# A change to a kernel

A Trainium2 kernel in raw Bass. Each change is traced through the code before it is run; then its result is given, and at the end why.

## The inputs

From the reference program:

~~~python
D_MODEL = 1024
BATCH = 1
SEQ = 1024
DEPTH = 1
N_META = 16
GRID_W = 64
HEAD_DIM = 64
N_Q_HEADS = 8
N_KV_HEADS = 2
GQA_GROUP = N_Q_HEADS // N_KV_HEADS
ATTN_WIDTH = N_Q_HEADS * HEAD_DIM
KV_WIDTH = N_KV_HEADS * HEAD_DIM
FOURIER_GROUPS = 8
FOURIER_GROUP_DIM = 64
FOURIER_WIDTH = FOURIER_GROUPS * FOURIER_GROUP_DIM
MIX_WIDTH = FOURIER_WIDTH + ATTN_WIDTH
IN_WIDTH = 2 * FOURIER_WIDTH + ATTN_WIDTH + 2 * KV_WIDTH + ATTN_WIDTH
SPLIT_POINTS = (FOURIER_WIDTH, 2 * FOURIER_WIDTH, 2 * FOURIER_WIDTH + ATTN_WIDTH,
                2 * FOURIER_WIDTH + ATTN_WIDTH + KV_WIDTH,
                2 * FOURIER_WIDTH + ATTN_WIDTH + 2 * KV_WIDTH)
Q_BLOCK = 128
ROPE_THETA = 10000.0
AXIS_ROT_DIM = HEAD_DIM // 2
AXIS_N_FREQ = AXIS_ROT_DIM // 2
EPS = 1e-6
ATT_HEADS = 8
ATT_WIDTH = ATT_HEADS * HEAD_DIM
CONV_GROUPS = 8
CONV_WIDTH = D_MODEL - ATT_WIDTH
CONV_K = 3
FFN_CONV_K = 3
D_FF = 2816
RMS_EPS = 1e-6
_drawn_inputs = setup_inputs
def setup_inputs(seed=0):
    out = dict(first_inputs(seed))
    for name, value in second_inputs(seed + 1).items():
        if name != "x":
            out[name + "_2"] = value
    return out
def setup_inputs(seed=0):
    import zlib
    import numpy as np
    out = dict(_drawn_inputs(seed))
    spreads = {}
    factors = {'b_fmix': 4.271, 'q_norm_g': 8.0, 'k_norm_g': 8.0}
    for name, (base, spread) in spreads.items():
        noise = np.random.default_rng([zlib.crc32(name.encode()), seed]).standard_normal(out[name].shape)
        drawn = base * np.exp(spread * noise) if base else spread * noise
        out[name] = __import__('jax').numpy.asarray(drawn.astype(out[name].dtype))
    for name, factor in factors.items():
        out[name] = (out[name] * factor).astype(out[name].dtype)
    return out
~~~

## The kernel

This version passes the check below. Parts that the changes do not touch are left out, as marked.

~~~python
from contextlib import ExitStack
import concourse.bass as bass
import numpy as np
from concourse import mybir
F32 = mybir.dt.float32
F32R = mybir.dt.float32r
ALU = mybir.AluOpType
ACT = mybir.ActivationFunctionType
AX = mybir.AxisListType.X
P = 128
D = 1024
KT = D // P
N_TOK = 1024
TT = N_TOK // P
META = 16
POS = N_TOK + META
# ... lines 17 to 21 left out
FW = 512
# ... lines 23 to 135 left out
MIX = mix_units()
# ... lines 137 to 185 left out
HT = FT // 2
STEPS_DOWN = 7 * HT
D1, D5, D6, D2, D7, D3, D4 = range(7)
# ... lines 189 to 198 left out
def f_low(q):
    if q < 4:
        return "t_lo", SUMS + q + 1
    if q < HT:
        return "up_lo", OPERANDS + 5 + 2 * (q - 4)
    return "t_lo", SUMS + 4 + q - HT + 1
# ... lines 205 to 213 left out
X2_IN = X1_IN + 8 * TT
SEMS = """
rows_in0 rows_in1 rows_in2 rows_in3 rows_in4 rows_in5 rows_in6 rows_in7 rows_in8
# ... lines 217 to 228 left out
dn_mm dn_sq dn_w_lo up_c up_s up_g up_f f_out f_stored
""".split()
def two_block_kernel(nc, a, const, scratch, out):
    ctx = ExitStack()
    with ctx:
        S = {name: ctx.enter_context(nc.semaphore(name)) for name in SEMS}
        TM = tm_signals()
        base = (nc.sbuf_base + 63) // 64 * 64
        def at(name, shape, first, dt=F32):
            size = int(np.prod(shape[1:]))
            assert first + size <= TOP, (name, first + size, TOP)
            return nc.alloc_sbuf_tensor_at(name, shape, dt, offset=base + 4 * first)
# ... lines 241 to 261 left out
        R1 = A0
# ... lines 263 to 265 left out
        for block_uses, first in (((N_A1,), R2 + 9216), ((N_A2, N_A4), R2 + 10240)):
            xn = at(f"xn{block_uses[0]}", [P, 2, D], first)
            for use in block_uses:
                XN[use] = xn
        GB = at("gain", [P, D], R2 + 12288)
        GROW = at("gain_rows", [KT, P], c1)
        GCOL = at("gain_columns", [P, KT], c1 + P)
        XALL = at("x_tiles", [P, KTILES, D], R2)
# ... lines 274 to 283 left out
        JUNK0 = at("junk0", [P, D], R2 + 20224)
# ... lines 285 to 287 left out
        CHA = at("channel_a", [P, 2, HALF], R1 + 16640)
        FEVEN = at("fold_even", [P, FOLDS], R1 + 16640)
        FT1 = at("f_out", [P, 4, N_TOK], R2 + 15824)
        A1 = at("u", [P, 2, KT, POS], R1, F32R)
# ... lines 292 to 296 left out
        GE = at("gate_e", [P, 2, N_TOK], R2 + 3584)
        KV = at("k_v", [P, KTILES, PAIR], R2 + 5632)
        QS = at("q_stack", [P, HEADS, N_TOK], R2, F32R)
# ... lines 300 to 308 left out
        GE2 = at("gate_e2", [P, 2, N_TOK], T0 + 2088)
# ... lines 310 to 313 left out
        PT = at("probs_t", [P, 2, TT, 4 * P], R1, F32R)
        PTM = at("probs_t_meta", [P, 4 * P], T0 + 4648, F32R)
        GE3 = at("gate_e3", [P, N_TOK], T0 + 5168)
        MIXA = at("mixed_a", [P, 2, 4, N_TOK], R1 + 9216, F32R)
        MFR = at("mixed_f_raw", [P, 4, N_TOK], R2)
        MIXF = at("mixed_f", [P, 2, 4, N_TOK], R1, F32R)
        H = at("h", [P, TT, D], R2)
        XR = at("x_again", [P, 2, FW], R2 + 13312)
        GF = at("final_gain", [P, D], R2 + 14336)
        JUNK = at("junk", [P, D], R2 + 15360)
        A2 = at("h2", [P, 2, KT, N_TOK], R1, F32R)
        B = R1 + 16384
        QS2 = [at(f"q2_stack{i}", [P, N_TOK], B + 1024 * i, F32R) for i in range(2)]
        KHH2 = [at(f"k2_hi_hi{i}", [P, N_TOK], B + 2048 + 1024 * i, F32R) for i in range(2)]
        KLL2 = [at(f"k2_lo_lo{i}", [P, N_TOK], B + 4096 + 1024 * i, F32R) for i in range(2)]
        ZL = at("softplus_part", [P, 2, N_TOK], B + 6144)
        ZS = at("softplus", [P, 3, N_TOK], B + 8192)
        WT = at("stick_w_t", [P, 2, TT, 2 * P], B + 11264, F32R)
        VH = at("v2_split", [P, TT, 2, 2, DH], B + 15360, F32R)
        VR = at("v2", [P, TT, FW], B + 17408)
        AT = at("att_out", [P, 2, PAIR], B + 21504)
        GT = at("gate_out", [P, 2, FW], B + 22016)
        PROD = at("cc_cx", [P, N_TOK + 2], c1)
        CY = at("conv_y", [P, N_TOK], c1 + 1032)
        CAUSALR = at("causal_raw", [P, P], c1 + 2056)
        ONE = at("one", [P, 2], c0 + 416)
        CTR = at("conv_raw", [P, 4, N_TOK], B)
        CTC = (at("conv_hi", [P, 4, N_TOK], B + 4096, F32R), at("conv_lo", [P, 4, N_TOK], B, F32R))
        ATR = at("att_raw", [P, 4, N_TOK], B + 17408)
        ATC = (at("att_hi", [P, 4, N_TOK], B + 8192, F32R), at("att_lo", [P, 4, N_TOK], B + 17408, F32R))
        GLD = at("merge_gates", [P, 2, 2, N_TOK], B + 12288)
        MT = at("merged", [P, 2, N_TOK], c1)
        MR = at("merged_split", [P, 2, KT, N_TOK], R1, F32R)
        Y = at("mix_out", [P, TT, D], R2)
        GP = at("post_gain", [P, D], R2 + 13312)
        JUNK2 = at("junk2", [P, D], R2 + 14336)
        XRR = at("x1_again", [P, 2, D], R2 + 15360)
        SIDE = at("w_side", [P, 2, 2, SLOT], R2 + 17408, F32R)
        UB = at("up_buf", [P, 2, N_TOK], c1)
        A4 = at("ffn_in", [P, 2, KT, N_TOK], R1, F32R)
        TSUM = at("ffn_in_sums", [P, 4, 2, 4, FW], R1 + 16384, F32R)
        TRAW = at("ffn_in_sums_raw", [P, 4, 2, 4, FW], R1 + 16384)
        FFS = at("ffn_mid", [P, 2, N_TOK], R2 + 15360)
        RAW2 = at("w_raw", [P, 2, WCH], R2 + 17408)
        WSUM = at("w_sums", [P, 3, QUARTER], R2 + 17408 + 2 * WCH)
        PART = at("product", [P, 2, KT, 2, FW], R1)
        Y2 = at("ffn_out", [P, TT, D], R1)
        FSUMS = at("ffn_mid_sums", [P, HT, FW], R1 + 8192)
        GL = at("last_gain", [P, D], R1 + 13824)
        JUNK3 = at("junk3", [P, FW], R1 + 14848)
        WT2 = at("w_down_sums", [P, HT, FW], R1 + 16384)
# ... lines 365 to 370 stand in the diff
            return PB[:, 2 * d:2 * d + 2, :].rearrange("p b n -> p (b n)")
        def pair_tiles(d):
            return PB[:, 2 * d:2 * d + 2, :].rearrange("p b (k n) -> p (b k) n", n=P)
        def tm_bank(n):
            return 4 + (n + 2 + (n >= T_Q)) % 4
        def turned_k(u):
            return PB[0:DH, u % 2, 0:PAIR].rearrange("p (g n) -> p g n", n=P)
        def slot(c):
            return WR[:, c % 4, 0, :], WR[:, c % 4, 1, :]
        def plain(r):
            return r.bitcast(F32)
        def raw_operand(m, o):
            if o in (S2, S3, S4):
                return WSUM[:, (S2, S3, S4).index(o), :]
            chunk = int(o in (S1, A22))
            first = QUARTER * int(o in (A12, A22))
            return (RAW2[:, chunk, first:first + QUARTER] if m % 2 else WS[:, chunk, first:first + QUARTER])
        def fast_slot(o):
            r, first = (C_UP + 4 + o // 2) % 4, QUARTER * (o % 2)
            return WR[:, r, 0, first:first + QUARTER], WR[:, r, 1, first:first + QUARTER]
        def moved(o, x):
            k, h = {A11: (0, 0), A12: (1, 0), S4: (1, 1)}.get(o, (None, None))
            if k is None:
                return TSUM[:, {S1: 0, S2: 1, S3: 2, A22: 3}[o], x, :, :]
            return A4[:, x, 4 * k:4 * k + 4, FW * h:FW * h + FW]
        def quadrants(m):
            b = 4 * ((m + 1) % 2)
            return {(0, 0): b, (0, 1): b + 1, (1, 0): b + 2, (1, 1): b + 3}
        def part_copy(m, i):
            return PART[:, m % 2, i, 1, :]
        def fast_tile(m, g):
            return pair(2 * ((m + 1) % 2) + g)
        def tokens_of(u):
            return (META + P * u, P) if u < TT else (0, META)
        def pair_place(p):
            r = DH * (p // 4 % 2)
            return slice(r, r + DH), slice(PAIR * (p % 4), PAIR * (p % 4) + PAIR), p % 4
# ... lines 408 to 418 left out
        def w_source(eng, q):
            n, i = divmod(q, HT)
            if n in (D5, D6, D7, D4):
                eng.wait_ge(S["up_sum"], w_summed(q, D2 if n == D4 else n))
# ... lines 423 to 454 left out
        scratch = dict(scratch)
        for name, shape in (("gates", (2, D, N_TOK)), ("att", (512, N_TOK)), ("conv", (512, N_TOK)), ("ffn_mid", (FF, N_TOK))):
            scratch[name] = nc.dram_tensor(f"scratch_{name}", shape, F32, kind="Internal").ap()
# ... lines 458 to 473 left out
        def _(sp):
# ... lines 475 to 478 left out
            for n, c in enumerate(ORDER):
                if c == 2:
                    small_loads(sp)
                if c == C_BR:
# ... lines 483 to 486 left out
                    for f in range(3):
                        sp.dma_start(ATR[:, f, :], scratch["att"][P * f:P * f + P, :]).then_inc(S["as_in"], 16)
                if c == C_BR + 1:
                    sp.wait_ge(S["z_mm"], STEPS)
                    sp.wait_ge(S["cv_st"], 64)
                    for f in range(4):
                        sp.dma_start(CTR[:, f, :], scratch["conv"][P * f:P * f + P, :]).then_inc(S["ct_in"], 16)
# ... lines 494 to 526 left out
            def store_mid(f):
                sp.wait_ge(S["up_f"], f + 2)
                sp.dma_start(scratch["ffn_mid"][P * f:P * f + P, :], FFS[:, f % 2, :]).then_inc(S[f"spill{f % 2}"], 16)
            down = a["w_down_2"][0]
            def load_f(q):
# ... lines 532 to 536 left out
                else:
                    sem, value = f_low(q - 4)
                    sp.wait_ge(S[sem], value)
                for x, (h, g) in enumerate(F_BLOCKS[n]):
                    j = i + HT * g
                    sp.wait_ge(S[f"spill{j % 2}"], GATES_OUT + 16 * (j // 2 + 1))
                    sp.dma_start(down_raw(q)[:, FW * x:FW * x + FW], scratch["ffn_mid"][P * j:P * j + P, FW * h:FW * h + FW])\
                        .then_inc(S[f"rows_in{q % 4}"], 16)
            def load_w(q):
                n, i = divmod(q, HT)
                if q < HT:
                    sp.wait_ge(S["up_used"], fast_done(FAST - 1, S1 if q < 8 else S2))
                if q == HT:
                    sp.wait_ge(S["up_lo"], OPERANDS)
                if q >= 4:
                    sem, value = w_low(q - 4)
                    sp.wait_ge(S[sem], value)
                for x, (g, h) in enumerate(W_BLOCKS[n]):
                    j = i + HT * g
                    dst = WT2[:, i, :] if n == D1 else WRL[:, q % 4, FW * x:FW * x + FW]
                    sp.dma_start(dst, down[P * j:P * j + P, FW * h:FW * h + FW]).then_inc(S[f"rows_in{4 + q % 4}"], 16)
            load_pair(0)
            load_pair(1)
            store_mid(0)
            load_pair(2)
            store_mid(1)
            for m in range(3, FAST):
                load_pair(m)
                store_mid(m - 1)
            load_f(0)
            load_f(1)
            store_mid(FT - 3)
            for q in range(4):
                load_w(q)
            store_mid(FT - 2)
            load_f(2)
            load_f(3)
            for q in range(4, 8):
                load_f(q)
                load_w(q)
            store_mid(FT - 1)
# ... lines 578 to 583 stand in the diff
                pool.wait_ge(S[f"w_staged{s}"], staged)
                if free is not None:
                    pool.wait_ge(S[used], free)
                w = width - 8
                pool.tensor_tensor(hi[:, w:width], WS[:, s, w:width], ZERO[:, :], ALU.add)
                pool.tensor_scalar(hi[:, 0:w], WS[:, s, 0:w], 1.0, 0.0, ALU.mult, ALU.add).then_inc(S["w_hi"], 1)
                pool.wait_ge(S["w_hi"], c + 1)
                pool.tensor_tensor(lo[:, 0:width], WS[:, s, 0:width], plain(hi[:, 0:width]),
                                   ALU.subtract).then_inc(S["w_split"], 1)
            pool.memset(ONE[:, 1:2], 1.0).then_inc(S["zero_set"], 1)
            pool.memset(ZERO[:, :], 0.0).then_inc(S["zero_set"], 1)
            pool.wait_ge(S["zero_set"], 2)
            peeled = C_KV + 4
            staged = [0, 0]
            for c in range(peeled):
                staged[c % 2] += 16 * len(w_dram[c][1])
                if c == C_FIN:
                    pool.wait_ge(S["v_chain"], REFINE * 3)
                elif c == C_DFT:
                    pool.wait_ge(S["fold_sum"], 2)
                elif c == C_DFT + 2:
                    pool.wait_ge(S["fold_sum"], 8)
                split(c, c % 2, *slot(c), w_dram[c][0], staged[c % 2], c - 3 if c >= 4 else None)
            pool.wait_ge(S["tm_free"], T_KV)
            pool.memset(plain(VV[:, TT, :, :]), 0.0).then_inc(S["vv_set"], 1)
            pool.memset(plain(VV[:, 0:TT, :, DH:2 * DH]), 1.0).then_inc(S["vv_set"], 1)
            pool.wait_ge(S["vv_set"], 2)
            pool.memset(plain(VV[0:META, TT, :, DH:2 * DH]), 1.0).then_inc(S["vv_set"], 1)
            pool.memset(plain(VV[META_LO:META_LO + META, TT, :, DH:2 * DH]), 1.0).then_inc(S["vv_set"], 1)
            pool.wait_ge(S["vv_set"], 4)
            def run(c_from, c_to, parts):
                whole = (c_to - c_from) // 4 * 4
                if whole:
                    with pool.Fori(0, whole // 4) as i:
                        for k in range(4):
                            c = c_from + k
# ... lines 620 to 628 left out
            def gated(p):
# ... lines 630 to 633 left out
                pool.tensor_tensor(OT[row, buf, :], OT[row, buf, :], AG[row, b % 2, PAIR * (p % 2):PAIR * (p % 2) + PAIR],
                                   ALU.mult).then_inc(S["o_out"], 1)
# ... lines 636 to 643 left out
            for i in range(STEPS):
                t = slice(P * (i % 4), P * (i % 4) + P)
# ... lines 646 to 650 left out
                pool.tensor_scalar(PTM[META_VLO:META_VLO + META, t], plain(PTM[0:META, t]), 1.0, 0.0,
                                   ALU.mult, ALU.add).then_inc(S["pt_meta"], 1)
# ... lines 653 to 678 left out
            def weight_sums(m):
# ... lines 680 to 688 left out
                pool.tensor_tensor(a21, a21, a22, ALU.add).then_inc(S["up_sum"], 1)
# ... lines 690 to 715 left out
        def _(pe):
# ... lines 717 to 1031 left out
            def mix(count):
                nonlocal at_unit, at_matmul
                for _ in range(count):
# ... lines 1035 to 1038 left out
                    if m == 0 and at_unit:
                        sem, value = mix_free(at_unit - 1, h)
                        pe.wait_ge(S[sem], value)
# ... lines 1042 to 1201 left out
            def down_tile(q, t):
                n, i = divmod(q, HT)
                bank = (0 if n in (D5, D2, D3) else 4) + t
                if i == 0:
# ... lines 1206 to 1211 left out
                    else:
                        pe.wait_ge(S["up_whole"], PARTS + {D7: 0, D3: 4, D4: 8}[n] + t + 1)
# ... lines 1214 to 1217 left out
            def down_operands(q):
                for sem, value in (f_low(q), w_low(q)):
                    pe.wait_ge(S[sem], value)
# ... lines 1221 to 1235 left out
        def _(act):
# ... lines 1237 to 1256 left out
            def guess_pair(s):
                if s == 0 or s == TT:
                    guess(P, s if s == 0 else 7 + s, 1, 1.0 / D, False)
                elif s < TT:
                    guess(P, s, 2, 1.0 / D, False, 7)
            def ready(n):
                name, value = TM[n]
                act.wait_ge(S[name], value)
# ... lines 1265 to 1277 left out
            def first_guess(group):
                guess(tokens_of(group[0])[1], group[0], len(group), 1.0 / D, False)
            def first_hi(t):
                first, rows = tokens_of(t)
                n = N_A1 + FIRST_TILES.index(t)
                for ks in (slice(0, 4), slice(4, KT)) if t < 2 else (slice(0, KT),):
# ... lines 1284 to 1293 left out
            def folded_hi(f):
                cols = slice(P * f, P * f + P)
                for h in range(2):
                    act.wait_ge(S["ft_mm"], 3 * f + h + 1)
                    act.activation(FC[:, 0, h, :, cols], PB[:, folded_bank(f, h), :].rearrange("p (i n) -> p i n", n=P),
# ... lines 1299 to 1302 left out
                act.activation(FCT[0:REST, :, cols], rest, ACT.Copy).then_inc(S["fc_hi"], 1)
                act.activation(FCT[REST_HI:REST_HI + REST, :, cols], rest, ACT.Copy).then_inc(S["fc_rest"], 1)
# ... lines 1305 to 1398 left out
            for f in range(4):
# ... lines 1400 to 1403 left out
                if f:
                    act.wait_ge(S["gate_out"], f)
                    act.dma_start(scratch["mixed_f"][P * (f - 1):P * f, :], FT1[:, f - 1, :]).then_inc(S["gate_stored"], 16)
            load_tables()
            act.wait_ge(S["gate_out"], 4)
            act.dma_start(scratch["mixed_f"][3 * P:4 * P, :], FT1[:, 3, :]).then_inc(S["f_gate_last"], 16)
# ... lines 1410 to 1438 left out
            def store_a_gate(f):
                act.wait_ge(S["fm_free"], U_AGATE + f + 1)
                act.dma_start(scratch["a_gate"][P * f:P * f + P, :], GE2[:, f % 2, :]).then_inc(S["gate_stored"], 16)
# ... lines 1442 to 1449 left out
            def load_a_gate(b):
# ... lines 1451 to 1454 left out
                act.dma_start(AG[r:r + DH, b % 2, :], scratch["a_gate"][DH * h:DH * h + DH, FW * c:FW * c + FW])\
# ... lines 1456 to 1481 left out
            for i in range(HEADS * TT):
# ... lines 1483 to 1488 left out
                if i == 5:
                    act.wait_ge(S["fm_free"], U_AGATE + 4)
                    act.dma_start(scratch["a_gate"][3 * P:4 * P, :], GE3[:, :]).then_inc(S["gate3_stored"], 16)
# ... lines 1492 to 1507 left out
                if i == HEADS * TT // 2 + 2:
                    act.dma_start(MFR[:, :, :], scratch["mixed_f"].rearrange("(k p) n -> p k n", p=P)).then_inc(S["mf_in"], 16)
# ... lines 1510 to 1523 left out
            def load_residual(m):
                c, u = divmod(m, TT)
                act.dma_start(XR[:, m % 2, :], a["x"][0, P * u:P * u + P, FW * c:FW * c + FW]).then_inc(S[f"res_in{m % 2}"], 16)
# ... lines 1527 to 1531 left out
            def hi_of_tile(n, dst, t):
                for ks in (slice(0, 4), slice(4, KT)) if n == N_A4 + TT - 1 else (slice(0, KT),):
# ... lines 1534 to 1540 left out
            for s in range(TT + LAG):
# ... lines 1542 to 1546 left out
                if 1 <= s <= TT:
                    t = s - 1
                    act.wait_ge(S["x1_out"], t + 1)
                    act.dma_start(scratch["x1"][P * t:P * t + P, :], H[:, t, :]).then_inc(S["x1_stored"], 16)
# ... lines 1551 to 1564 left out
            def stack_hi(u, h):
                kind, cols = MIX[u][0], slice(FW * h, FW * h + FW)
                mix_ready(act, u, h)
                for x in range(2):
                    r = DH * x
                    if kind == "q":
                        act.activation(QS2[x][r:r + DH, cols], mix_bank(h)[r:r + DH, :], ACT.Copy,
                                       scale=DH ** -0.5).then_inc(S["st_a"], 1)
                    else:
                        for q in (r, DH - r):
                            act.activation(KHH2[x][q:q + DH, cols], mix_bank(h)[r:r + DH, :],
# ... lines 1576 to 1594 left out
            def x1_rows(t):
                return scratch["x1"][P * t:P * t + P, :]
# ... lines 1597 to 1608 left out
            def send():
                while unsent:
# ... lines 1611 to 1613 left out
                    act.dma_start(scratch["gates"][g, P * f:P * f + P, FW * h:FW * h + FW], GT[:, n % 2, :])\
# ... lines 1615 to 1634 left out
            def store_attended(p):
                row = slice(DH * (p // 4 % 2), DH * (p // 4 % 2) + DH)
                first, col = DH * (p // 4), P * (stick_tile(2 * p) // 2 * 2)
                act.wait_ge(S["at_out"], p + 1)
                act.dma_start(scratch["att"][first:first + DH, col:col + PAIR], AT[row, p % 2, :])\
                   .then_inc(S[f"at_st{p % 2}"], 16)
            def store_conv(f):
                act.wait_ge(S["mix_v"], 4 * f + 4)
                act.dma_start(scratch["conv"][P * f:P * f + P, :], CY[:, :]).then_inc(S["cv_st"], 16)
            def load_gates(f):
                for g in range(2):
                    act.dma_start(GLD[:, f % 2, g, :], scratch["gates"][g, P * f:P * f + P, :]).then_inc(S[f"gate_in{f % 2}"], 16)
# ... lines 1647 to 1649 left out
            def split_hi(raw, hi, f, loaded, value, done):
                act.wait_ge(S[loaded], value)
# ... lines 1652 to 1691 left out
            act.dma_start(ATR[:, 3, :], scratch["att"][P * 3:P * 4, :]).then_inc(S["as_in"], 16)
# ... lines 1693 to 1717 left out
            def load_x1(t):
                act.dma_start(XRR[:, t % 2, :], x1_rows(t)).then_inc(S[f"res_in{t % 2}"], 16)
# ... lines 1720 to 1724 left out
            for s in range(TT + LAG):
# ... lines 1726 to 1732 left out
                if 1 <= s <= TT:
                    t = s - 1
                    act.wait_ge(S["x2_out"], t + 1)
                    act.dma_start(scratch["x2"][P * t:P * t + P, :], Y[:, t, :]).then_inc(S["x2_stored"], 16)
# ... lines 1737 to 1789 left out
            classic_first(0, 1)
            sum_hi(1, 1)
            for o in range(4):
                operand_hi(0, o)
            gelu(0)
            sum_hi(2, 2)
            classic_first(1, 0)
            for m in range(FAST):
                for o in range(7):
                    if o in (A11, S1, S2, S3):
                        product_copy(m, o)
                    if m == 0 and o == A11:
                        operand_hi(0, S3)
                        operand_hi(0, S4)
                        operand_hi(0, A22)
                        classic_first(1, 1)
                    if m == 0 and o == S2:
                        sum_hi(3, 3)
                    if m == FAST - 1 and o in (S4, A22):
                        for q in range(2):
                            down_hi(2 * (o == A22) + q)
                    if o == A22:
                        act.wait_ge(S["up_whole"], 4 * m + 3)
                        unit_first(CLASSIC + m, 0, fast_tile(m, 0))
                    if m == 0 and o >= S2:
                        operand_hi(1, o - S2)
                    elif 0 < m < FAST - 1:
                        operand_hi(m + 1, o)
                    if o == (S3 if m == 0 else S2):
                        gelu(CLASSIC + m - 1)
                if m == 0:
                    operand_hi(1, S4)
                    operand_hi(1, A22)
                act.wait_ge(S["up_whole"], 4 * m + 4)
                unit_first(CLASSIC + m, 1, fast_tile(m, 1))
            down_hi(4)
# ... lines 1826 to 1832 stand in the diff
                act.activation(dst, PB[:, bank, :], ACT.Copy).then_inc(S["up_copy"], 1)
# ... lines 1834 to 1844 stand in the diff
            for m in range(4):
                load_x2(m)
            for q in range(6, STEPS_DOWN):
                down_hi(q)
                for n in (D1, D5):
                    if q == HT * (n + 1) + 3:
                        for t in range(4):
                            keep(n, t)
                if q in (HT * (D2 + 1) + 6, HT * (D7 + 1) + 6, HT * (D3 + 1) + 5):
                    n = q // HT - 1
                    turn = {D2: 1, D7: 2, D3: 3}[n]
                    for t in range(4):
                        act.wait_ge(S["up_whole"], PARTS + 4 * turn + t + 1)
                        source, col = {D2: (Y2[:, t, 0:FW], 8 + t), D7: (Y2[:, 4 + t, FW:D], 12 + t),
                                       D3: (Y2[:, t, FW:D], t)}[n]
# ... lines 1860 to 1867 stand in the diff
                else:
# ... lines 1869 to 1881 stand in the diff
            jobs = [0]
            def mark(ins):
                chain[0] += 1
                ins.then_inc(S["v_chain"], 1)
                return chain[0]
            def link(ins):
                v.wait_ge(S["v_chain"], mark(ins))
            def refine(rows, col, n, scale, dst, step=1):
                jobs[0] += 1
                ss, m, y, ya, yb, dst = (b[0:rows, col:col + step * (n - 1) + 1:step] for b in (SS, MM, YY, YA, YB, dst))
                v.wait_ge(S["rs_y"], jobs[0])
                mark(v.tensor_scalar(m, ss, scale, EPS, ALU.mult, ALU.add))
                link(v.scalar_tensor_tensor(out=ya, in0=y, scalar=-0.5, in1=y, op0=ALU.mult, op1=ALU.mult))
                link(v.tensor_tensor(yb, ya, m, ALU.mult))
                link(v.scalar_tensor_tensor(out=dst, in0=yb, scalar=1.5, in1=y, op0=ALU.add, op1=ALU.mult))
            def ready(n):
                name, value = TM[n]
                v.wait_ge(S[name], value)
            def refine_pair(s):
                if s == 0 or s == TT:
                    refine(P, s if s == 0 else 7 + s, 1, 1.0 / D, RX)
                elif s < TT:
                    refine(P, s, 2, 1.0 / D, RX, 7)
            def normalise(use, t, src, rstd, rows=P):
                n = use + t
                if t >= 2:
                    v.wait_ge(S["nt_mm"], 2 * (n - 1))
                v.scalar_tensor_tensor(out=XN[use][0:rows, n % 2, :], in0=src, scalar=rstd, in1=GB[0:rows, :],
                                       op0=ALU.mult, op1=ALU.mult).then_inc(S["nt_xn"], 1)
            def lo_of_tile(n, dst, first, rows=P):
                by_half = n in (N_A1 + 1, N_A1 + 2, N_A4 + TT - 1)
                for ks in (slice(0, 4), slice(4, KT)) if by_half else (slice(0, KT),):
                    v.wait_ge(S["nt_hi"], 2 * n + ks.stop // 4)
                    v.tensor_tensor(dst[:, 1, ks, first:first + rows], pair_tiles(n % 2)[:, ks, 0:rows],
                                    plain(dst[:, 0, ks, first:first + rows]), ALU.subtract)\
# ... lines 1917 to 1921 left out
            def first_refine(group):
                refine(tokens_of(group[0])[1], group[0], len(group), 1.0 / D, RX)
            def first_norm(t):
# ... lines 1925 to 1927 left out
                v.scalar_tensor_tensor(out=XN[N_A1][0:rows, n % 2, :], in0=XALL[0:rows, t, :], scalar=RX[0:rows, t:t + 1],
                                       in1=pair(3)[0:rows, :], op0=ALU.mult, op1=ALU.mult).then_inc(S["nt_xn"], 1)
            def first_lo(t):
                lo_of_tile(N_A1 + FIRST_TILES.index(t), A1, *tokens_of(t))
            def fold(f):
# ... lines 1933 to 1939 left out
                mark(v.tensor_tensor(e[:, 1:FOLD], u[:, 1:FOLD], u[:, POS - 1:FOLD:-1], ALU.add))
# ... lines 1941 to 1943 left out
                v.tensor_tensor(both[:, 0, HALF + 1:FOLDS], e[:, HALF - 1::-1], e[:, HALF + 1:FOLDS],
                                ALU.add).then_inc(S["fold_sum"], 1)
                v.tensor_copy(both[:, 1, HALF - 1:HALF], u[:, 3 * HALF:3 * HALF + 1])
                v.tensor_tensor(both[:, 1, 0:HALF - 1], u[:, POS - 1:3 * HALF:-1], u[:, FOLD + 1:3 * HALF], ALU.add)
                v.tensor_tensor(both[:, 1, HALF + 1:FOLDS], u[:, 3 * HALF:POS], u[:, 3 * HALF:FOLD:-1],
                                ALU.subtract).then_inc(S["fold_sum"], 1)
            def folded_lo(f):
                cols = slice(P * f, P * f + P)
                for h in range(2):
                    v.wait_ge(S["fc_hi"], 3 * f + h + 1)
                    v.tensor_tensor(FC[:, 1, h, :, cols], PB[:, folded_bank(f, h), :].rearrange("p (i n) -> p i n", n=P),
                                    plain(FC[:, 0, h, :, cols]), ALU.subtract).then_inc(S["fc_lo"], 1)
                v.wait_ge(S["fc_hi"], 3 * f + 3)
                v.wait_ge(S["fc_rest"], f + 1)
                v.tensor_tensor(FCT[REST_LO:REST_LO + REST, :, cols], folded_rest(f),
                                plain(FCT[0:REST, :, cols]), ALU.subtract).then_inc(S["fc_lo"], 1)
# ... lines 1960 to 1994 left out
            link(v.tensor_scalar(GAINS[:, 0, :], GAINS[:, 0, :], -DH ** -0.5, None, ALU.mult))
            for q in range(2):
# ... lines 1997 to 1999 left out
                v.tensor_tensor(ROPE[:, 2 * q, :, :], ROPER[:, 0, :, :], gain, ALU.mult)
                mark(v.tensor_tensor(ROPE[:, 2 * q + 1, :, :].rearrange("p t (f e) -> p t f e", e=2),
                                     ROPER[:, 1, :, :].rearrange("p t (f e) -> p t f e", e=2), swapped, ALU.mult))
# ... lines 2003 to 2012 left out
            for h in range(2):
# ... lines 2014 to 2024 left out
                for j in range(4):
# ... lines 2026 to 2031 left out
                    v.tensor_tensor(FT1[:, j, last:last - 2 * (HALF - drop):-2], CHA[:, j % 2, 0:HALF - drop],
                                    PB[:, tm_bank(n + 1), 0:HALF - drop], ALU.add).then_inc(S["tm_free"], 1)
# ... lines 2034 to 2038 left out
            def rotate_rest(n, m, q, t, rows, nh, src, YN, YC, YS, RQ):
# ... lines 2040 to 2043 left out
                ins = v.tensor_tensor(heads(YN[0:rows, 0:w]), heads(src[0:rows, 0:w]),
                                      RSTD[0:rows, col:col + nh].unsqueeze(2).broadcast_to([rows, nh, DH]), ALU.mult)
# ... lines 2046 to 2050 left out
                mark(v.tensor_tensor(heads(YC[0:rows, 0:w]), heads(YN[0:rows, 0:w]),
                                     ROPE[0:rows, 2 * q, t, :].unsqueeze(1).broadcast_to([rows, nh, DH]), ALU.mult))
                link(v.tensor_tensor(pairs(YS[0:rows, 0:w]), pairs(YN[0:rows, 0:w])[:, :, :, ::-1],
                                     ROPE[0:rows, 2 * q + 1, t, :].rearrange("p (f e) -> p f e", e=2).unsqueeze(1)
                                     .broadcast_to([rows, nh, DH // 2, 2]), ALU.mult))
                if m >= 2:
                    v.wait_ge(S["pr_t"], m - 1)
                v.tensor_tensor(RQ[0:rows, m % 2, 0:w], YC[0:rows, 0:w], YS[0:rows, 0:w], ALU.add).then_inc(S["pr_rope"], 1)
# ... lines 2059 to 2082 left out
            for f in range(4):
                e = GE[:, f % 2, :]
                v.wait_ge(S["gate_sig"], f + 1)
                v.tensor_tensor(e, pair(F_GATE_PAIRS[f]), e, ALU.mult).then_inc(S["fm_free"], 1)
                v.wait_ge(S["fm_free"], f + 1)
                v.tensor_tensor(FT1[:, f, :], FT1[:, f, :], e, ALU.mult).then_inc(S["gate_out"], 1)
            v.wait_ge(S["gate_stored"], 48)
            def q_lo(u):
                cols = slice(P * u, P * u + P)
                v.wait_ge(S["pr_hi"], u + 1)
                v.tensor_tensor(QS[DH:P, :, cols], pair_tiles(u % 2)[0:DH, :, :], plain(QS[0:DH, :, cols]),
# ... lines 2094 to 2100 left out
            def a_gate(f):
                e = GE2[:, f % 2, :]
                v.wait_ge(S["gate_sig"], 4 + f + 1)
                v.tensor_tensor(e, pair(A_GATE_PAIRS[f]), e, ALU.mult).then_inc(S["fm_free"], 1)
            def a_gate_half(h):
                e = GE3[:, FW * h:FW * h + FW]
                v.wait_ge(S["gate3_sig"], h + 1)
                v.tensor_tensor(e, PB[:, 2 * A_GATE_PAIRS[3] + h, :], e, ALU.mult).then_inc(S["fm_free" if h else "gate_half"], 1)
# ... lines 2109 to 2112 left out
            def probs_lo(i, groups=range(3)):
                t = i % 4
                for g in groups:
# ... lines 2116 to 2119 left out
                    else:
                        kts = slice(4 * g, 4 * g + 4)
                        v.tensor_tensor(PT[:, 1, kts, P * t:P * t + P], PB[:, 3 + g, :].rearrange("p (k n) -> p k n", n=P),
                                        plain(PT[:, 0, kts, P * t:P * t + P]), ALU.subtract).then_inc(S["pt_lo"], 1)
            def attended(p):
# ... lines 2125 to 2130 left out
                v.tensor_tensor(OT[row, buf, :], PB[0:DH, 6 + p % 2, 0:PAIR],
                                RC[:, PAIR * (p % 2):PAIR * (p % 2) + PAIR], ALU.mult).then_inc(S["o_bank"], 1)
# ... lines 2133 to 2158 left out
            def residual(m):
                c, u = divmod(m, TT)
                ready(T_OUT + m)
                v.wait_ge(S[f"res_in{m % 2}"], 16 * (m // 2 + 1))
                v.tensor_tensor(H[:, u, FW * c:FW * c + FW], PB[:, tm_bank(T_OUT + m), :], XR[:, m % 2, :],
                                ALU.add).then_inc(S["tm_free"], 1)
# ... lines 2165 to 2167 left out
            for s in range(TT + LAG + 1):
# ... lines 2169 to 2176 left out
                if s < TT:
                    v.scalar_tensor_tensor(out=H[:, s, :], in0=H[:, s, :], scalar=RX[:, s:s + 1], in1=GF[:, :],
                                           op0=ALU.mult, op1=ALU.mult).then_inc(S["x1_out"], 1)
# ... lines 2180 to 2184 left out
            def stack_lo(u, h):
                kind, n = MIX[u]
                cols = slice(FW * h, FW * h + FW)
                v.wait_ge(S["st_a"], 12 * n + (2 * (h + 1) if kind == "q" else 4 + 4 * (h + 1)))
                for x in range(2):
                    r = DH * x
                    if kind == "q":
                        v.scalar_tensor_tensor(out=QS2[x][DH - r:P - r, cols], in0=mix_bank(h)[r:r + DH, :],
                                               scalar=DH ** -0.5, in1=plain(QS2[x][r:r + DH, cols]),
                                               op0=ALU.mult, op1=ALU.subtract).then_inc(S["st_v"], 1)
                    else:
                        for q in (r, DH - r):
                            v.tensor_tensor(KLL2[x][q:q + DH, cols], mix_bank(h)[r:r + DH, :],
                                            plain(KHH2[x][r:r + DH, cols]), ALU.subtract).then_inc(S["st_v"], 1)
            def exponent(i):
# ... lines 2200 to 2206 left out
                link(v.scalar_tensor_tensor(out=soft[:, first:last + 1], in0=z, scalar=0.0, in1=l, op0=ALU.max, op1=ALU.add))
                link(v.tensor_tensor_scan(ZL[:, i % 2, n - 1::-1], ONE[:, 0:1].broadcast_to([P, n]),
                                          soft[:, last:first - 1 if first else None:-1], 0.0, ALU.mult, ALU.add))
                v.tensor_tensor(s, z, l, ALU.subtract).then_inc(S["z_e"], 1)
            def weights_lo(i, g):
# ... lines 2212 to 2217 left out
                cols = slice(P * (t % 2), P * (t % 2) + P)
                v.tensor_tensor(WT[:, 1, 4 * g:4 * g + w, cols], PB[:, 4, 0:P * w].rearrange("p (k n) -> p k n", n=P),
                                plain(WT[:, 0, 4 * g:4 * g + w, cols]), ALU.subtract).then_inc(S["wt_lo"], 1)
            def attended2(p):
                row = slice(DH * (p // 4 % 2), DH * (p // 4 % 2) + DH)
# ... lines 2223 to 2227 left out
                v.tensor_tensor(AT[row, p % 2, :], PB[DH:P, 5, 0:PAIR], AT[row, p % 2, :], ALU.add).then_inc(S["at_out"], 1)
            nf = 2 * FT
            def evacuate(place):
                for u, h in DONE.get(place, ()):
                    kind, f = MIX[u]
                    cols = slice(FW * h, FW * h + FW)
                    if kind in ("q", "k"):
                        stack_lo(u, h)
                    elif kind == "cx":
# ... lines 2237 to 2239 left out
                        v.tensor_tensor(prod, mix_bank(h), prod, ALU.mult).then_inc(S["mix_v"], 1)
                    elif kind == "cb":
                        mix_ready(v, u, h)
                        v.wait_ge(S["cv_y"], 6 * f + 3 * h + 3)
                        v.tensor_tensor(CY[:, cols], mix_bank(h), CY[:, cols], ALU.mult).then_inc(S["mix_v"], 1)
            def conv_pass(f, h, tap):
                cols = slice(FW * h, FW * h + FW)
                taken = PROD[:, 2 - tap + FW * h:2 - tap + FW * h + FW]
                weight = VEC[:, 2 - tap, nf + f:nf + f + 1]
                if tap == 0:
# ... lines 2250 to 2252 left out
                    v.tensor_scalar(CY[:, cols], taken, weight, None, ALU.mult).then_inc(S["cv_y"], 1)
                else:
                    v.wait_ge(S["cv_y"], 6 * f + 3 * h + tap)
                    v.scalar_tensor_tensor(out=CY[:, cols], in0=taken, scalar=weight, in1=CY[:, cols],
                                           op0=ALU.mult, op1=ALU.add).then_inc(S["cv_y"], 1)
# ... lines 2258 to 2295 left out
            for f in range(KT):
                v.wait_ge(S["gl_sig"], f + 1)
                v.wait_ge(S["br_mm"], f + 1)
                v.tensor_tensor(MT[:, 1, :], pair(branch_pair(f, 0)), GLD[:, f % 2, 1, :], ALU.mult).then_inc(S["mg_free"], 1)
# ... lines 2300 to 2302 left out
                v.tensor_tensor(MT[:, 0, :], pair(branch_pair(f, 1)), GLD[:, f % 2, 0, :], ALU.mult).then_inc(S["mg_free"], 1)
                v.wait_ge(S["mg_free"], 2 * f + 2)
                v.tensor_tensor(MT[:, 0, :], MT[:, 0, :], MT[:, 1, :], ALU.add).then_inc(S["mg_t"], 1)
# ... lines 2306 to 2308 left out
            for s in range(TT + LAG):
# ... lines 2310 to 2312 left out
                if s < TT:
                    link(v.scalar_tensor_tensor(out=Y[:, s, :], in0=Y[:, s, :], scalar=RX[:, s:s + 1], in1=GP[:, :],
                                                op0=ALU.mult, op1=ALU.mult))
                    v.wait_ge(S[f"res_in{s % 2}"], X1_IN + 16 * (s // 2 + 1))
                    v.tensor_tensor(Y[:, s, :], Y[:, s, :], XRR[:, s % 2, :], ALU.add).then_inc(S["x2_out"], 1)
# ... lines 2318 to 2325 left out
            def difference(op, of, less):
                mark(v.tensor_tensor(summed(op, 1), quarter(*of, 0), quarter(*less, 0), ALU.subtract))
                link(v.tensor_tensor(summed(op, 0), quarter(*of, 1), quarter(*less, 1), ALU.subtract))
                v.tensor_tensor(summed(op, 1), summed(op, 1), summed(op, 0), ALU.add).then_inc(S["t_sum"], 1)
            def less_sum(op, of, less, after):
                v.wait_ge(S["t_sum"], after)
                link(v.tensor_tensor(summed(op, 1), quarter(*of, 0), summed(less, 1), ALU.subtract))
                v.tensor_tensor(summed(op, 1), summed(op, 1), quarter(*of, 1), ALU.add).then_inc(S["t_sum"], 1)
            def less_parts(op, of, less):
                mark(v.tensor_tensor(summed(op, 1), quarter(*of, 0), plain(TSUM[:, less, 0, :, :]), ALU.subtract))
                link(v.tensor_tensor(summed(op, 0), quarter(*of, 1), plain(TSUM[:, less, 1, :, :]), ALU.subtract))
                v.tensor_tensor(summed(op, 1), summed(op, 1), summed(op, 0), ALU.add).then_inc(S["t_sum"], 1)
# ... lines 2338 to 2340 left out
            def taps(f, g, source, done):
# ... lines 2342 to 2344 left out
                v.scalar_tensor_tensor(out=UB[:, g, 1:N_TOK], in0=source[:, 0:N_TOK - 1], scalar=w1,
                                       in1=UB[:, g, 1:N_TOK], op0=ALU.mult, op1=ALU.add).then_inc(S["up_s"], 1)
                v.wait_ge(S["up_s"], n)
                v.scalar_tensor_tensor(out=UB[:, g, 2:N_TOK], in0=source[:, 0:N_TOK - 2], scalar=w0,
                                       in1=UB[:, g, 2:N_TOK], op0=ALU.mult, op1=ALU.add).then_inc(S[done], 1)
            def classic_taps(f, g):
                taps(f, g, pair((2 * f + g + 2) % 4), "fm_free")
            def gated_mid(f):
# ... lines 2353 to 2355 left out
                v.tensor_tensor(FFS[:, f % 2, :], UB[:, 0, :], UB[:, 1, :], ALU.mult).then_inc(S["up_f"], 1)
            def whole(m, to, i, sem, value):
                bank = PB[:, quadrants(m)[to], :]
                v.wait_ge(S[sem], value)
                v.tensor_tensor(bank, bank, part_copy(m, i), ALU.add).then_inc(S["up_whole"], 1)
            def down_f_sum(q):
# ... lines 2362 to 2364 left out
                if n == D5:
                    ins = v.tensor_tensor(total, raw[:, 0:FW], raw[:, FW:2 * FW], ALU.add)
                elif n == D6:
                    sem, value = f_low(q - HT)
                    v.wait_ge(S[sem], value)
# ... lines 2370 to 2376 left out
            def down_w_sum(q):
# ... lines 2378 to 2382 left out
                else:
                    sem, value = w_low(q - HT)
                    v.wait_ge(S[sem], value)
# ... lines 2386 to 2411 left out
                v.wait_ge(S["up_copy"], 4 * m + 1)
                whole(m, (0, 0), 0, "up_used", fast_done(m, A12))
                gated_mid(CLASSIC + m - 1)
                whole(m, (1, 1), 1, "up_copy", 4 * m + 4)
                if m == FAST - 1:
                    down_f_lo(0)
                    down_f_lo(1)
                whole(m, (0, 1), 2, "up_used", fast_done(m, S4))
                if m == FAST - 1:
                    down_f_lo(2)
                    down_f_lo(3)
                whole(m, (1, 0), 3, "up_used", fast_done(m, A22))
                v.wait_ge(S["up_whole"], 4 * m + 4)
                for g in range(2):
                    taps(CLASSIC + m, g, fast_tile(m, g), "up_bank")
            gated_mid(FT - 1)
            def collect(n, t):
                turn = {D6: 0, D2: 1, D7: 2, D3: 3}[n]
                left, right = Y2[:, t, 0:FW], Y2[:, t, FW:D]
                below = Y2[:, 4 + t, FW:D]
                v.wait_ge(S["w_used"], C_DOWN + HT * (n + 1))
                if n == D6:
                    v.wait_ge(S["up_copy"], PARTS + 4 + t + 1)
                    ins = v.tensor_tensor(right, PB[:, 4 + t, :], below, ALU.add)
                elif n == D2:
                    ins = v.tensor_tensor(left, PB[:, t, :], left, ALU.add)
                elif n == D7:
                    v.wait_ge(S["up_whole"], PARTS + t + 1)
                    ins = v.tensor_tensor(below, PB[:, 4 + t, :], below, ALU.add)
                else:
                    ins = v.tensor_tensor(right, PB[:, t, :], right, ALU.add)
                ins.then_inc(S["up_whole"], 1)
            def weigh(m, cols, n):
                v.wait_ge(S["dn_sq"], n)
                mark(v.tensor_tensor(Y2[:, m, cols], Y2[:, m, cols], GL[:, cols], ALU.mult))
            def squares_of(m, count):
                v.tensor_tensor(SS[:, m:m + count], SS[:, m:m + count], SS[:, 8 + m:8 + m + count],
                                ALU.add).then_inc(S["rs_ss"], 1)
# ... lines 2450 to 2456 stand in the diff
                if q + 1 < STEPS_DOWN:
                    if (q + 1) // HT in F_SUM_TURN:
                        down_f_sum(q + 1)
                    if (q + 1) // HT in W_SUM_TURN:
                        down_w_sum(q + 1)
                if q >= HT:
                    down_f_lo(q)
                    down_w_lo(q)
                for n in (D6, D2, D7, D3):
                    if q == HT * (n + 1) + 3:
                        for t in range(4):
                            collect(n, t)
                for t in range(4):
                    if q == HT * (D7 + 1) + 4 + t:
                        weigh(t, lower, t + 1)
                    if q == HT * (D7 + 1) + 8 + t:
                        weigh(4 + t, upper, 4 + t + 1)
                if q == HT * (D3 + 1) + 6:
                    v.wait_ge(S["dn_sq"], 12)
                    squares_of(0, 4)
                if q == HT * (D3 + 1) + 7:
                    for t in range(4):
                        weigh(t, upper, 12)
                if q == HT * (D3 + 1) + 8:
                    refine(P, 0, 4, 1.0 / D, RSTD)
                    v.wait_ge(S["v_chain"], chain[0])
                    last(0, every)
            for m in range(1, 4):
                last(m, every)
            for t in range(4):
                m = 4 + t
                v.wait_ge(S["dn_sq"], 12 + t + 1)
                squares_of(m, 1)
                mark(v.tensor_tensor(Y2[:, m, lower], PB[:, 4 + t, :], GL[:, lower], ALU.mult))
                refine(P, m, 1, 1.0 / D, RSTD)
                v.wait_ge(S["v_chain"], chain[0])
                for cols in (lower, upper) if t == 3 else (every,):
                    last(m, cols)
# ... lines 2495 to 2518 left out
def constants():
# ... lines 2520 to 2523 left out
    j = np.arange(N_TOK)
    row, col = j // grid - (N_TOK // grid) // 2, j % grid - grid // 2
# ... lines 2526 to 2536 left out
    for g in range(2):
        s = slice(DH * g, DH * g + DH)
# ... lines 2539 to 2560 left out
_SCRATCH = {"mixed_f": (512, N_TOK), "a_gate": (512, N_TOK), "x1": (N_TOK, D), "merged": (2 * P, N_TOK), "x2": (N_TOK, D)}
def kernel(**inputs):
# ... lines 2563 to 2573 left out
    scratch = {name: nc.dram_tensor(f"scratch_{name}", shape, F32, kind="Internal").ap()
               for name, shape in _SCRATCH.items()}
    out = nc.dram_tensor("out_0", (1, N_TOK, D), F32, kind="ExternalOutput").ap()
    two_block_kernel(nc, a, const, scratch, out)
    r = run_bass_kernel_spmd(nc, [arrays], core_ids=[0])
    return r.results[0]["out_0"]
~~~

## The check

Each version is built for the chip and then run in the instruction-level simulator with its race detector on. The run must end, and the outputs must be finite and agree with the reference within bounds. A version can fail by a data race, a semaphore race, a deadlock, NaN or inf, wrong values, a read of memory that it has not written, or a refusal by the build. The simulator fills memory that was never written with NaN and refuses most reads of bytes that still belong to an earlier tile. The race detector takes semaphore waits and drains, with what follows from them, as order. Queue order serves between TensorE's matmuls and transposes, except in the row-tile case below; on another engine it does not order a compute instruction's write after an earlier compute instruction's read, whatever the distance. It also counts as data races, when nothing orders them, two engines on one PSUM bank and 32-partition quadrant, reads included; two matmuls from different row tiles of one tiling mode into one bank and quadrant; and two Pool instructions in which different Q7 cores both read or both write the same 16 partitions, the cores being counted from each operand's start partition. A wait on an engine's compute instruction covers its earlier compute instructions. Most reads of SBUF or PSUM bytes last written under another tensor's name are refused, padding included.

## Change 1, to the kernel above

~~~diff
--- before.py
+++ after.py
@@ -365,6 +365,7 @@
         FS = at("ffn_split", [P, 4, 2, FW], R1 + 22016, F32R)
         FRL = at("ffn_mid_again", [P, 2, 2 * FW], R1 + 26112)
         XF = at("x2_again", [P, 4, D], R1 + 28160)
+        XG = at("x2_again_last", [P, 4, D], R1 + 8192)
         WRL = at("w_down_raw", [P, 4, 2 * FW], R2 + 17408)
         PB = ctx.enter_context(nc.psum_tensor("psum", [P, 8, 512], F32))
         def pair(d):
@@ -578,6 +579,19 @@
             for q in range(8, STEPS_DOWN):
                 load_f(q)
                 load_w(q)
+                if q == HT * D4 + 4:
+                    sem, value = f_low(HT * D4 - 1)
+                    sp.wait_ge(S[sem], value)
+                    for m in range(4, TT):
+                        sp.dma_start(XG[:, m - 4, :], scratch["x2"][P * m:P * m + P, :]).then_inc(S[f"res_in{m % 2}"], 16)
+            for m in range(TT - 1):
+                sp.wait_ge(S["f_out"], m + 1)
+                sp.dma_start(out[0, P * m:P * m + P, :], Y2[:, m, :]).then_inc(S["f_stored"], 16)
+            for h in range(2):
+                cols = slice(FW * h, FW * h + FW)
+                sp.wait_ge(S["f_out"], TT + h)
+                sp.dma_start(out[0, N_TOK - P:N_TOK, cols], Y2[:, TT - 1, cols]).then_inc(S["f_stored"], 16)
+            sp.wait_ge(S["f_stored"], 16 * (TT + 1))
         @block.gpsimd
         def _(pool):
             def split(c, s, hi, lo, width, staged, free, used="w_used"):
@@ -1826,7 +1840,7 @@
             down_hi(5)
             gelu(FT - 1)
             def load_x2(m):
-                act.dma_start(XF[:, m % 4, :], scratch["x2"][P * m:P * m + P, :]).then_inc(S[f"res_in{m % 2}"], 16)
+                act.dma_start(XF[:, m, :], scratch["x2"][P * m:P * m + P, :]).then_inc(S[f"res_in{m % 2}"], 16)
             def keep(n, t):
                 act.wait_ge(S["w_used"], C_DOWN + HT * (n + 1))
                 dst, bank = (Y2[:, t, 0:FW], 4 + t) if n == D1 else (Y2[:, 4 + t, FW:D], t)
@@ -1834,11 +1848,6 @@
             def square(source, col, n):
                 act.activation(JUNK3[:, :], source, ACT.Square, accum_out=SS[:, col:col + 1]).then_inc(S["dn_sq"], 1)
                 act.wait_ge(S["dn_sq"], n)
-            def store(m):
-                act.wait_ge(S["f_out"], m + 1)
-                act.dma_start(out[0, P * m:P * m + P, :], Y2[:, m, :]).then_inc(S["f_stored"], 16)
-                if m + 4 < TT:
-                    load_x2(m + 4)
             act.wait_ge(S["up_used"], fast_done(FAST - 1, A22))
             load_tables()
             act.dma_start(GL[:, :], a["norm_ffn_post_2"][0, :].partition_broadcast(P)).then_inc(S["gains_in"], 16)
@@ -1860,8 +1869,6 @@
                         square(source, col, 4 * (turn - 1) + t + 1)
                 if q == HT * (D3 + 1) + 7:
                     guess(P, 0, 4, 1.0 / D, True)
-            for m in range(4):
-                store(m)
             for t in range(4):
                 if t < 3:
                     act.wait_ge(S["dn_mm"], t + 1)
@@ -1869,13 +1876,6 @@
                     act.wait_ge(S["w_used"], C_DOWN + STEPS_DOWN)
                 square(PB[:, 4 + t, :], 4 + t, 12 + t + 1)
                 guess(P, 4 + t, 1, 1.0 / D, True)
-                if t:
-                    store(4 + t - 1)
-            for h in range(2):
-                cols = slice(FW * h, FW * h + FW)
-                act.wait_ge(S["f_out"], TT + h)
-                act.dma_start(out[0, N_TOK - P:N_TOK, cols], Y2[:, TT - 1, cols]).then_inc(S["f_stored"], 16)
-            act.wait_ge(S["f_stored"], 16 * (TT + 1))
         @block.vector
         def _(v):
             chain = [0]
@@ -2450,7 +2450,7 @@
             def last(m, cols):
                 v.wait_ge(S[f"res_in{m % 2}"], X2_IN + 32 * (m // 4 + 1))
                 v.scalar_tensor_tensor(out=Y2[:, m, cols], in0=Y2[:, m, cols], scalar=RSTD[:, m:m + 1],
-                                       in1=XF[:, m % 4, cols], op0=ALU.mult, op1=ALU.add).then_inc(S["f_out"], 1)
+                                       in1=(XF, XG)[m // 4][:, m % 4, cols], op0=ALU.mult, op1=ALU.add).then_inc(S["f_out"], 1)
             lower, upper, every = slice(0, FW), slice(FW, D), slice(0, D)
             v.wait_ge(S["gains_in"], 80)
             for q in range(HT - 1, STEPS_DOWN):
~~~

### Trace

1. The diff, hunk by hunk:
 - Hunk 1 adds `XG`, `[P, 4, D]` at `R1 + 8192`.
 - Hunk 2, SP: at `q == HT * D4 + 4` it adds a wait on `f_low(HT * D4 - 1)` and loads of x2 rows 4 to 7 into `XG`, on `res_in0` and `res_in1`. After the loop come the output stores, `f_out` waits and the final `f_stored` wait.
 - Hunk 3: `load_x2` indexes `XF[:, m, :]`.
 - Hunk 4 removes `store` from ACT, and with it the loads of m = 4 to 7.
 - Hunks 5 and 6 remove the calls of `store`, the last half-row stores and the final wait from ACT.
 - Hunk 7: `last` reads `(XF, XG)[m // 4][:, m % 4, cols]`.

2. Space of `XG`. FT = 2816 / 128 = 22, so HT = 11 and STEPS_DOWN = 77. `XG` takes 4 * 1024 = 4096 words, R1 + 8192 to R1 + 12288. `Y2` takes 8 * 1024 = 8192 words from R1 and ends exactly at R1 + 8192. `FSUMS` is 11 * 512 = 5632 words, R1 + 8192 to R1 + 13824. `GL` begins at 13824, `JUNK3` at 14848, `WT2` at 16384. Among the tensors in use this late, only `FSUMS` is overlaid; no region grows.

3. Can the XG load overwrite a live `FSUMS`? D4 is index 6, so HT * D4 = 66 and the wait is on `f_low(65)`: `"t_lo", SUMS + 4 + 65 - 11 + 1`, that is SUMS + 59. It is raised by the low part of step 65, the last step of D3. At q = 70, `load_f(70)` has already waited on `f_low(66)`, SUMS + 60 on the same semaphore, so the new wait is met at once and cannot stall SP. A wait on a Vector instruction covers the earlier Vector ones, including the sums of D3 made before it. The body of `down_f_lo` and the membership of `F_SUM_TURN` are left out, so whether D4 touches `FSUMS` is not printed. The chosen wait points to its last use in D3. No fault is shown here.

4. Source rows. `scratch["x2"]` is stored by ACT with `x2_stored`, and the line that waits for it is left out. Nothing printed separates the SP read from the older ACT read in this respect, since SP comes after ACT's `down_hi(65)` through the low part of that step. This stays unseen rather than faulted.

5. Stores. Vector raises `f_out` once for each of rows 0 to 6, then twice for row 7 because `(lower, upper) if t == 3`. SP waits m + 1 for m = 0 to 6, then 8 and 9. First trip: row 0 after `f_out` 1. Middle: row 3 after 4. Last: the upper half after 9. `f_stored` receives 7 * 16 + 2 * 16 = 144, and the wait is 16 * 9 = 144. All increments are needed, so this wait is sound. SP reaches the stores only after all loads through q = 76, and none of these depends on `f_out`. ACT's remaining work no longer waits on `f_out`, and no cycle appears.

6. What went with ACT's `store`? Its first line was `act.wait_ge(S["f_out"], m + 1)`, and it stood before `load_x2(m + 4)`. For those loads it did two things: it held the XF slot until its reader finished, and it held the increments of loads 4 to 7 behind the earlier `last` waits. The separate `XG` replaces the first. The second needs a count.

7. Count on `res_in0`, with base X2_IN. ACT issues load 0 and load 2 in `for m in range(4): load_x2(m)`, before `down_hi(6)`: 16 each. SP now issues load 4 and load 6: 16 each. `last(m)` waits for `X2_IN + 32 * (m // 4 + 1)`: +32 for m = 0 and 2, +64 for m = 4 and 6. `res_in1` is the same with rows 1, 3, 5, 7. The +64 waits need all four loads, so rows 4 to 7 are safe.

8. Can +32 be reached by something other than loads 0 and 2? Before the change, load 4 was issued after `f_out` 1, raised by `last(0)`, which had itself waited for +32. Any increment beyond +32 therefore came after both loads had landed. `res_in1` was likewise guarded: load 5 waited for `f_out` 2, which follows the wait of `last(1)`.

9. After the change, SP issues load 4 once its q = 70 loads are issued. Those need `f_low(66)` and `w_low(66)`, which Vector raises in its loop trip q = 66. `last(0)` runs at `q == HT * (D3 + 1) + 8`, that is q = 66 + 8 = 74. So SP can issue load 4 up to several steps before Vector reaches the +32 wait, and nothing in the added code makes SP wait for that wait.

10. Does ACT's issue of loads 0 and 2, far earlier at step 6, give an order? SP comes after ACT's issue through `down_hi(65)` and the low part, but that is the issue, not the completion. The Trainium skill's page on DMA bandwidth and descriptors says that DMAs are not ordered against each other by queue or engine, and warns that two DMAs in flight on one semaphore let a wait for the earlier one pass on the later one's increments. No printed line between step 6 and step 74 waits for `res_in0` or `res_in1` to reach X2_IN + 32.

11. A concrete schedule: load 0 gives +16 and load 2 is delayed. Load 4 lands in `XG` and gives +32. `last(0)` passes, and `last(2)`, which waits for the same +32, passes too and reads `XF[:, 2, :]` while load 2 may still be writing. For parity 1, load 5 can stand in for load 3 in the same way. The wait can be met by different increments, and the unprotected read of `XF` is its consequence.

12. Remaining checks. `last` on VectorE takes two SBUF tensors and a `[P, 1]` scalar, all starting at partition 0, with equal `cols` widths, so the operand is legal. `(XF, XG)[m // 4]` picks XF for m = 0 to 3 and XG for 4 to 7, and the SP index m - 4 agrees with m % 4. Every byte of `XG` read was written under that name. `XF[:, m, :]` is called only with m = 0 to 3, within bounds.

13. Weighing. Space, store counts, operand choice and progress close. The `FSUMS` reuse rests on left-out lines but has a fitting wait. The fault is the shared `res_in0`/`res_in1`: loads 4 to 7 lost the order behind the +32 waits. With usual timing the values would probably be right, since the XF loads have about sixty steps to land, so wrong values or NaN are unlikely to come first. The ordering check does not depend on that luck. The forecast is a semaphore race at the X2_IN + 32 waits, with a data race on `XF` as the second form of the same fault.

Verdict before the run: it fails with a semaphore race (chance of passing: 9 in 100).

### Result

The version failed with a semaphore race.

~~~text
SemaphoreRace: DVE (I-20941) waits for semaphore $189 res_in0 >= 224, which can be met by Activation (I-16388) (incremented it to 208), Activation (I-16390) (incremented it to 224) and also by SP (I-888) (incremented it to 240), SP (I-890) (incremented it to 256): on hardware the wait may pass after either.
~~~

## Trying a fix

Step 9 found this fault. DVE's `res_in0 >= 224` is the wait of `last(0)`, X2_IN being 192. Activation's 208 and 224 are loads 0 and 2; SP's 240 and 256 are loads 4 and 6. `res_in1` has the same slip, so SP must wait for both counts.

~~~diff
--- before.py
+++ after.py
@@ -583,4 +583,6 @@
                     sem, value = f_low(HT * D4 - 1)
                     sp.wait_ge(S[sem], value)
+                    for s in range(2):
+                        sp.wait_ge(S[f"res_in{s}"], X2_IN + 32)
                     for m in range(4, TT):
                         sp.dma_start(XG[:, m - 4, :], scratch["x2"][P * m:P * m + P, :]).then_inc(S[f"res_in{m % 2}"], 16)
~~~

SP now issues loads 4 to 7 only after loads 0 to 3 have landed. Increments beyond 224 therefore follow those that the `X2_IN + 32` waits count, and the 256 waits still need all four. ACT issues its loads before `down_hi(6)`, without depending on this SP point, so no cycle appears. No count or space changes. What remains is a fault that the race hid, in the reuse of `FSUMS` or the order behind `scratch["x2"]`, both on left-out lines. Chance of passing: 88 in 100.

The patched version passed the check.

The run confirms that the two SP waits cure the race, and no fault showed behind it; the patched version was not run on a chip. They hold loads 4 to 7, and SP's loads after them, until loads 0 to 3 have landed. "is the wait of `last(0)`" is too definite: `last(2)` waits for the same 224, and the message names no row.

## Why change 1 failed

The rule behind the message is this: on a semaphore that DMAs raise by 16 each, a wait for at least a count that the waiter does not already know to be reached is sound only if each increment that it did not count is ordered after the wait, or after the increments that it counted. The Trainium skill's DMA page agrees: two DMAs in flight on one semaphore can fill each other's count. Before the change, `store(m)` waited for `f_out` ahead of `load_x2(m + 4)`, which put those loads behind `last(m)` and its wait.

A chip would be exposed to a stale `XF` read. The early ACT loads make it unlikely in time, and no chip run shows it (not run).

The trace in hindsight. Steps 6 to 9 decided it and hold: the removed `f_out` wait, the +32 count, and SP's step 70 against Vector's step 74. Step 9's claim that Vector raises those values in trip 66 rests on the left-out bodies of `down_f_lo` and `w_low`. Steps 3 and 4 leave the last `FSUMS` use and the `x2_stored` wait to left-out lines; the patched version keeps the place of `XG` and its loads from SP, and passes, which settles both for the simulator as patched.

To carry over. When a change moves an increment of a shared semaphore that DMAs raise, or removes a wait ahead of it, list each wait on that semaphore that does not count the increment and whose count the waiter does not already know to be reached, and check that the increment is still ordered after that wait or after the increments that the wait counts; otherwise restore such an order, raise the wait so that it needs all of these increments, or give the increment its own semaphore.
